# A change to a kernel

A Trainium2 kernel in Tile. Each change is traced through the code before it is run; then its result is given, and at the end why.

## The inputs

From the reference program:

~~~python
D_MODEL = 1024
BATCH = 1
SEQ = 256
DEPTH = 1
MEM_LEN = 256
D_CONV = D_MODEL
CONV_KERNEL = 31
D_SHORT = D_MODEL
SHORT_KERNEL = 3
D_POOL = D_MODEL
POOL_WINDOWS = (2, 4, 8, 16)
N_POOL_GROUPS = 4
POOL_GROUP = D_POOL // N_POOL_GROUPS
N_BRANCHES = 3
D_IN_PROJ = 2 * D_CONV + 3 * D_SHORT + D_POOL + N_BRANCHES * D_MODEL
N_XHEADS = 4
XHEAD_DIM = D_MODEL // N_XHEADS
N_EXPERTS = 32
TOP_K = 4
D_EXPERT = D_MODEL
SWIGLU_LIMIT = 7.0
SWIGLU_ALPHA = 1.702
EXPERT_BLOCK = 128
DEEPNORM_ALPHA = float((2 * DEPTH) ** 0.25)
DEEPNORM_BETA = float((8 * DEPTH) ** -0.25)
LN_EPS = 1e-5
kernel_name = "hybrid_conv_pool_xattn_moe_deepnorm"
~~~

The reference program's inputs, by name, type and shape:

~~~text
x: float32 [1, 256, 1024]
mem: float32 [1, 256, 1024]
mem_ln_g: float32 [1024]
mem_ln_b: float32 [1024]
w_in: float32 [1, 1024, 9216]
b_in: float32 [1, 9216]
conv_a_w: float32 [1, 31, 1024]
conv_a_b: float32 [1, 1024]
ln_a_g: float32 [1, 1024]
ln_a_b: float32 [1, 1024]
w_a_out: float32 [1, 1024, 1024]
b_a_out: float32 [1, 1024]
conv_b_w: float32 [1, 3, 1024]
w_b_out: float32 [1, 1024, 1024]
pool_w: float32 [1, 4, 256, 256]
pool_scale: float32 [1, 1024]
w_mix_out: float32 [1, 1024, 1024]
ln1_g: float32 [1, 1024]
ln1_b: float32 [1, 1024]
w_xq: float32 [1, 1024, 1024]
w_xk: float32 [1, 1024, 1024]
w_xv: float32 [1, 1024, 1024]
w_xo: float32 [1, 1024, 1024]
ln2_g: float32 [1, 1024]
ln2_b: float32 [1, 1024]
router_w: float32 [1, 1024, 32]
router_b: float32 [1, 32]
w_gu: float32 [1, 32, 1024, 2048]
b_gu: float32 [1, 32, 2048]
w_down: float32 [1, 32, 1024, 1024]
b_down: float32 [1, 32, 1024]
ln3_g: float32 [1, 1024]
ln3_b: float32 [1, 1024]
~~~

## The kernel

This version passes the check below. Parts that the changes do not touch are left out, as marked.

~~~python
from contextlib import ExitStack
from collections import deque
import numpy as np
import concourse.bass as bass
import concourse.tile as tile
from concourse import mybir
from concourse.bass import ds
from concourse._compat import with_exitstack
FP = mybir.dt.float32
FR = mybir.dt.float32r
BF = mybir.dt.bfloat16
I32 = mybir.dt.int32
AF = mybir.ActivationFunctionType
OP = mybir.AluOpType
AX = mybir.AxisListType.X
PSUM = bass.MemoryType.PSUM
D = 1024
T = 256
NE = 32
TAPS = 31
CAP = 64
# ... lines 22 to 26 left out
PC = {}
_n = 0
for _name, _w in (("b_in", 72), ("conv_a", 8 * TAPS), ("conv_a_b", 8), ("ln_a_g", 8), ("ln_a_b", 8),
                  ("b_a_out", 8), ("conv_b", 24), ("pool_scale", 8), ("inv", 64), ("mem_g", 8), ("mem_b", 8),
                  ("ln2_g", 8), ("ln2_b", 8), ("router", 256), ("router_b", 32), ("b_gu", 512)):
    PC[_name] = _n
    _n += _w
NPAR = _n
NPAR1 = PC["router"]
NATIVE_IN = (48, 49, 50, 51, 52, 53, 54, 55)
def dense_order():
# ... lines 38 to 46 left out
    for i in range(8):
        o += [("b_out", i), ("in", 56 + i), ("in", 64 + i)]
    o += [("in", 48 + i) for i in range(8)]
    o += [("xk", i) for i in range(8)]
    o += [("a_out", i) for i in range(8)]
    o += [("mix", (kp, h)) for h in range(2) for kp in range(4)]
    o += [("xv", (kp, 1)) for kp in range(4)]
    o += [("xq", i) for i in range(8)]
    o += [("xo", (0, 0)), ("xo", (0, 1)), ("xo", (1, 0)), ("xo", (1, 1)),
          ("xo", (2, 0)), ("xo", (3, 0)), ("xo", (2, 1)), ("xo", (3, 1))]
    return o
# ... lines 58 to 65 stand in the diff
        self._e, self._c, self._k = engine, clock, key
    def __getattr__(self, name):
        f = getattr(self._e, name)
        def call(*args, **kw):
            o = kw.get("out", args[0] if args else None)
            n = 1
            for x in o.shape[1:]:
                n *= x
            if self._k == "pe":
                rate = n / 2400.0
                if name == "transpose":
                    t = rate * 2
                else:
                    t = rate if args[1].dtype == FR else 4 * rate
            else:
                src = kw.get("in_", args[1] if len(args) > 1 else None)
                if name in ("bn_stats", "tensor_reduce"):
                    n = 1
                    for x in src.shape[1:]:
# ... lines 85 to 91 left out
def trunk(ctx, tc, xT, xn, mem, wd, wm, bdn, par, rows, out, upto=None):
    nc = tc.nc
    clock = {"pe": 6.0, "dve": 4.0, "step": 0, "hold": 0}
    ACT, POOL, SP = nc.scalar, nc.gpsimd, nc.sync
    PE, DVE = Paced(nc.tensor, clock, "pe"), Paced(nc.vector, clock, "dve")
    ctx.enter_context(tc.manual_schedule())
    perm = ctx.enter_context(tc.tile_pool(name="perm", bufs=1))
    ringA = ctx.enter_context(tc.tile_pool(name="ringA", bufs=1))
    dense = ExitStack()
    early = ExitStack()
    ep = early.enter_context(tc.tile_pool(name="early", bufs=1, side="right"))
    bp = dense.enter_context(tc.tile_pool(name="big", bufs=1))
    big = {k: None for k in range(9)}
    dp = dense.enter_context(tc.tile_pool(name="dense", bufs=1))
    pp = dense.enter_context(tc.tile_pool(name="dpsum", bufs=1, space=PSUM))
    def slot(k, shape, dt, name):
        return bp.tile(shape, dt, name=name, tag=f"b{k}")
    raw, whi, wlo = {}, {}, {}
    LOOK = 2
    def load(u):
# ... lines 112 to 124 stand in the diff
    load(0)
    SP.dma_start(out=x_raw[:, pieces[1]], in_=xT[:, pieces[1]])
    SP.dma_start(out=x_raw[:, pieces[2]], in_=xT[:, pieces[2]])
    load(1)
    pt = perm.tile([128, NPAR], FP, name="par")
    SP.dma_start(out=pt[:, :NPAR1], in_=par[:, :NPAR1])
    load(2)
    memn = ep.tile([128, 2, D], FP, name="memn", tag="e1")
    SP.dma_start(out=memn, in_=mem.rearrange("(c p) d -> p c d", p=128))
    def pc(name, j, n=1):
        return pt[:, PC[name] + j:PC[name] + j + n]
    jp = dp.tile([128, 128], I32, name="jp", tag="z5")
    POOL.iota(jp, pattern=[[1, 128]], base=0, channel_multiplier=-1)
    ident = perm.tile([128, 128], FP, name="ident")
    DVE.tensor_scalar(ident, jp, 0.0, None, op0=OP.is_equal)
    ones = perm.tile([128, 128], FP, name="ones")
    DVE.memset(ones, 1.0 / D)
    eps = perm.tile([128, 1], FP, name="eps")
    DVE.memset(eps, EPS)
    onesb = perm.tile([128, 128], BF, name="onesb")
    DVE.memset(onesb, 1.0)
    below = perm.tile([128, 128], BF, name="below")
    DVE.tensor_scalar(below, jp, 0.0, None, op0=OP.is_gt)
    slots = perm.tile([128, CAP], FP, name="slots")
    POOL.iota(slots, pattern=[[1, CAP]], base=1, channel_multiplier=0, allow_small_or_imprecise_dtypes=True)
    def split(hi, lo, src):
        ACT.activation(hi, src, AF.Copy)
        DVE.tensor_tensor(lo, src, hi, op=OP.subtract)
# ... lines 153 to 164 left out
    def tmp(name, dt=FP, w=T):
        return dp.tile([128, w], dt, name=name, tag="t1", bufs=6)
    def pd(name="pd"):
        return pp.tile([128, 512], FP, name=name, tag="pd", bufs=5)
    def ptile(name="pt"):
        return pp.tile([128, 512], FP, name=name, tag="pt", bufs=3)
# ... lines 171 to 184 left out
    def mm_tok(u, acc, hi, lo, rw, kp, first, last):
        for c in range(2):
            for k in range(2):
                kk = 2 * kp + k
# ... lines 189 to 210 left out
    def at(key, fn):
        later.setdefault(key, []).append(fn)
    def ln_rows(pool, j, **kw):
        r = pool.tile([128, 2, D], FP, name=f"rows{j}", **kw)
        for a in range(2):
            POOL.dma_start(out=r[:, a, :], in_=rows[2 * j + a:2 * j + a + 1, :].to_broadcast([128, D]))
        return r
    def ln_tiles(n):
        st = perm.tile([128, 2, 2, 6], FP, name=f"st{n}", tag="ln_st")
        mv = perm.tile([128, 2, 2], FP, name=f"mv{n}", tag="ln_mv")
        rs = perm.tile([128, 3, 2], FP, name=f"rs{n}", tag="ln_rs")
        return st, mv, rs
    def ln_part(t, c, h, st):
        DVE.bn_stats(out=st[:, c, h, :], in_=t[:, c, h * 512:(h + 1) * 512])
# ... lines 225 to 233 left out
    def ln_apply(o, t, c, mv, rs, g, b):
        DVE.scalar_tensor_tensor(t[:, c, :], t[:, c, :], mv[:, c, 0:1], g, op0=OP.subtract, op1=OP.mult)
        DVE.scalar_tensor_tensor(o[:, c, :], t[:, c, :], rs[:, 1, c:c + 1], b, op0=OP.mult, op1=OP.add)
    def ln_unit(o, t, c, mv, rs, act):
        if act:
            ACT.activation(o[:, c, :], t[:, c, :], AF.Identity, scale=rs[:, 1, c:c + 1], bias=rs[:, 2, c:c + 1])
        else:
            DVE.tensor_scalar(o[:, c, :], t[:, c, :], mv[:, c, 0:1], rs[:, 1, c:c + 1],
                              op0=OP.subtract, op1=OP.mult)
    def transposed(src, evac):
        for j in range(4):
            p = ptile("tr").rearrange("p (d t) -> p d t", d=2)
            for c in range(2):
                for d in range(2):
                    k = 2 * j + d
                    PE.transpose(p[:, d, c * 128:(c + 1) * 128], src[:, c, k * 128:(k + 1) * 128], ident)
            evac(j, p)
    def mem_norm():
        st, mv, rs = ln_tiles(0)
# ... lines 253 to 258 left out
    def mem_transpose():
        def ev(j, p):
            for d in range(2):
                k = 2 * j + d
                ACT.activation(memT[:, k, :], p[:, d, :], AF.Identity, scale=pc("mem_g", k), bias=pc("mem_b", k))
        transposed(memn, ev)
    upad = [ep.tile([128, TAPS - 1 + T], FP, name=f"u{i}") for i in range(8)]
    for i in range(8):
        POOL.memset(upad[i][:, :TAPS - 1], 0.0)
    def conv_tap(i, k):
        a, w = aconv[:, i, :], pc("conv_a", i * TAPS + k)
        if k == 0:
            DVE.tensor_scalar(a, upad[i][:, 0:T], w, pc("conv_a_b", i), op0=OP.mult, op1=OP.add)
        else:
            DVE.scalar_tensor_tensor(a, upad[i][:, k:k + T], w, a, op0=OP.mult, op1=OP.add)
    def conv_pair(i):
        for k in range(TAPS):
            bgadd(lambda k=k: (conv_tap(i, k), conv_tap(i + 1, k)))
    an_hi = an_lo = None
    csum = {}
    def conv_sum(i):
        if i == 0:
            csum["s"] = perm.tile([128, T], FP, name="csum", tag="lgT")
            DVE.tensor_tensor(csum["s"], aconv[:, 0], aconv[:, 1], op=OP.add)
        else:
            for j in range(2):
# ... lines 285 to 293 stand in the diff
            PE.matmul(box["p"], ones, src(), start=True, stop=True)
        def center():
            for h in range(2):
                s = slice(4 * h, 4 * h + 4)
                DVE.tensor_tensor(aconv[:, s], aconv[:, s], box["p"][:, None, :].to_broadcast([128, 4, T]),
                                  op=OP.subtract)
                ACT.activation(sq[:, s], aconv[:, s], AF.Square)
        def tree():
            DVE.tensor_tensor(sq[:, 0:2], sq[:, 0:2], sq[:, 2:4], op=OP.add)
            DVE.tensor_tensor(sq[:, 4:6], sq[:, 4:6], sq[:, 6:8], op=OP.add)
            DVE.tensor_tensor(sq[:, 0:2], sq[:, 0:2], sq[:, 4:6], op=OP.add)
            DVE.tensor_tensor(sq[:, 0], sq[:, 0], sq[:, 1], op=OP.add)
        def fin():
            std = tmp("std")
            ACT.activation(std, box["p"], AF.Sqrt, bias=eps)
            DVE.reciprocal(std, std)
            box["r"] = std
        def quarter(h):
            s = slice(2 * h, 2 * h + 2)
            DVE.tensor_tensor(aconv[:, s], aconv[:, s], box["r"][:, None, :].to_broadcast([128, 2, T]), op=OP.mult)
            for i in range(2 * h, 2 * h + 2):
                ACT.activation(sq[:, i, :], aconv[:, i, :], AF.Sigmoid, bias=pc("ln_a_b", i), scale=pc("ln_a_g", i))
                DVE.tensor_scalar(aconv[:, i, :], aconv[:, i, :], pc("ln_a_g", i), pc("ln_a_b", i),
                                  op0=OP.mult, op1=OP.add)
        def finish(h):
            s = slice(2 * h, 2 * h + 2)
# ... lines 320 to 336 left out
    def pool_in(c, p):
# ... lines 338 to 343 left out
        src, k, n = cur, 1, 0
        while k < win:
            dst = wpad[1 + n % 2]
            DVE.tensor_tensor(dst[:, :, PADW:], src[:, :, PADW:], src[:, :, PADW - k:PADW - k + T], op=OP.add)
            src, k, n = dst, 2 * k, n + 1
# ... lines 349 to 373 left out
        ACT.activation(t, p, AF.Identity, bias=pc("b_in", 24 + i))
# ... lines 375 to 388 left out
    state = {}
    def ev_q(i, p):
        h, j = divmod(i, 2)
        if j == 0:
            state["q", h] = dp.tile([128, 2, T], FP, name="q", tag=f"z{h % 2}")
        ACT.activation(state["q", h][:, j, :], p, AF.Copy, scale=1.0 / 16.0)
    def scores(h):
        q = state["q", h]
        sp = ptile("sc").rearrange("p (c m) -> p c m", c=2)
        for c in range(2):
            for kd in range(2):
                PE.matmul(sp[:, c, :], q[:, kd, c * 128:(c + 1) * 128], K[:, 2 * h + kd, :],
                          start=(kd == 0), stop=(kd == 1))
        mx = dp.tile([128, 4], FP, name="mx", tag="mx", bufs=2)
        DVE.tensor_reduce(out=mx[:, 0:2], in_=sp, axis=AX, op=OP.max, negate=True)
        pr = dp.tile([128, 2, T], FP, name="pr", tag=f"z{2 + h % 2}")
        for c in range(2):
            ACT.activation(pr[:, c, :], sp[:, c, :], AF.Exp, bias=mx[:, c:c + 1], accum_out=mx[:, 2 + c:3 + c])
        DVE.reciprocal(mx[:, 2:4], mx[:, 2:4])
        for c in range(2):
            DVE.tensor_scalar(pr[:, c, :], pr[:, c, :], mx[:, 2 + c:3 + c], None, op0=OP.mult)
        state["pr", h] = pr
    def prob_t(h):
        p = ptile("prT").rearrange("p (m t) -> p m t", m=2)
        for mc in range(2):
            for c in range(2):
                PE.transpose(p[:, mc, c * 128:(c + 1) * 128], state["pr", h][:, c, mc * 128:(mc + 1) * 128], ident)
        t = dp.tile([128, 2, T], FP, name="prTs", tag=f"z{4 + h % 2}")
        ACT.activation(t, p, AF.Copy)
        state["prT", h] = t
    def pv(h):
        t = state["prT", h]
        p = ptile("pv").rearrange("p (d t) -> p d t", d=2)
        for d in range(2):
            c0 = h * 256 + d * 128
# ... lines 424 to 436 stand in the diff
    def evac(u, kind, arg, p):
        if kind == "in":
            if arg < 8:
                state["pa"] = p
            elif arg < 16:
                i = arg - 8
                sg = sigm(p, arg, tmp("sg"))
                DVE.scalar_tensor_tensor(upad[i][:, TAPS - 1:], state["pa"], pc("b_in", i), sg,
                                         op0=OP.add, op1=OP.mult)
                if i % 2 == 1:
                    conv_pair(i - 1)
# ... lines 448 to 458 left out
            elif arg < 56:
                sigm(p, arg, state["sa"][:, arg - 48, :])
            elif arg < 64:
                sg = sigm(p, arg, tmp("sb"))
# ... lines 463 to 473 left out
        elif kind == "a_out":
            t = tmp("ya")
            DVE.scalar_tensor_tensor(t, p, pc("b_a_out", arg), state["sa"][:, arg, :], op0=OP.add, op1=OP.mult)
            DVE.tensor_tensor(m[:, arg, :], m[:, arg, :], t, op=OP.add)
            split_late(state["m_hi"][:, arg, :], state["m_lo"][:, arg, :], m[:, arg, :])
        elif kind == "xq":
            ev_q(arg, p)
    operand = {"in": lambda: (x_hi, x_lo, x_raw), "xk": lambda: (None, None, memT),
               "b_out": lambda: (bu_hi, bu_lo, None), "a_out": lambda: (an_hi, an_lo, None),
               "xq": lambda: (state["x1_hi"], state["x1_lo"], None)}
    def step(u):
# ... lines 485 to 490 left out
        run_pend()
        if kind in operand:
            p = mm_ch(u, *operand[kind]())
            clock["dve"] = max(clock["dve"], clock["pe"])
            evac(u, kind, arg, p)
        elif kind == "pool":
            mm_pool(u, arg)
        else:
            kp, h = arg
            if kp == 0:
                state["acc", h] = [pd("acc") for _ in range(2)]
# ... lines 502 to 508 stand in the diff
                        ACT.activation(state["V"][:, c, h * 512:(h + 1) * 512], acc[c], AF.Copy)
            else:
                hi, lo = (state["m_hi"], state["m_lo"]) if kind == "mix" else (state["o_hi"], state["o_lo"])
                mm_tok(u, acc, hi, lo, None, kp, kp == 0, kp == 3)
                if kp == 3:
                    if h == 0:
                        state["ln"] = ln_tiles(1 if kind == "mix" else 2)
                    for c in range(2):
                        residual(state["x1"], acc, h, c)
                        ln_part(state["x1"], c, h, state["ln"][0])
        clock["dve"] = max(clock["dve"], clock["pe"] - 3.0)
        for f in later.pop(("post", u), []):
            f()
        run_bg(clock["pe"] + SLACK)
    first = {ka: u for u, ka in enumerate(ORDER)}
    at(("post", first["in", 9]), mem_norm)
    at(("post", first["in", 12]), mem_transpose)
    for h in range(4):
        u = first["xq", 2 * h + 1]
        at(("post", u + 1), lambda h=h: scores(h))
        at(("post", u + 3), lambda h=h: prob_t(h))
        at(("post", u + 4), lambda h=h: pv(h))
    def ln1_tail():
        x1, (st, mv, rs), r = state["x1"], state["ln"], state["rows1"]
        ln_scale(None, st, mv, rs, False)
# ... lines 534 to 544 stand in the diff
        if i == 0:
            split_raw(0)
    split_raw(1)
# ... lines 548 to 613 stand in the diff
        return mq.tile([128, 512], FP, name=name, tag="mi", bufs=2)
    lq = misc("lg")
    for c in range(2):
        PE.transpose(lq[:, c * NE:(c + 1) * NE], lgT[:, c * 128:(c + 1) * 128], ident[:NE, :NE])
    sh = [128, 2, NE]
# ... lines 619 to 657 stand in the diff
    PE.matmul(pq[:, NE:2 * NE], below, selb[:, 1, :], start=False, stop=True)
# ... lines 659 to 682 stand in the diff
                k = 2 * j + d
                n = 0
                for part in (yh, yl):
                    for c in range(2):
# ... lines 687 to 712 stand in the diff
            PE.transpose(hT[:, q].rearrange("p a b -> p (a b)"), hs[:, q * 128:(q + 1) * 128], ident)
        hb = mw.tile([128, 4, 2, CAP], FP, name="hb", tag="hb", bufs=2)
        DVE.tensor_tensor(hb, hT, bias.rearrange("p (q h) -> p q h", h=2)[:, :, :, None]
                          .to_broadcast([128, 4, 2, CAP]), op=OP.add)
        sg = mw.tile([128, 4, CAP], FP, name="sg", tag="sg", bufs=2)
        DVE.tensor_scalar(hb[:, :, 0, :], hb[:, :, 0, :], LIMIT, None, op0=OP.min)
        ACT.activation(sg, hb[:, :, 0, :], AF.Sigmoid, scale=SWISH)
# ... lines 720 to 732 stand in the diff
        return hs
    def evac_y(ys, yp, po):
        ACT.activation(ys[po:po + 64, 0:512], yp[0:64, :], AF.Copy)
        DVE.tensor_copy(out=ys[po:po + 64, 512:1024], in_=yp[64:128, :])
    def hpt():
        return mq.tile([128, 512], FP, name="hp", tag="hp", bufs=2)
# ... lines 739 to 745 stand in the diff
                p = misc("sc")
                PE.matmul(p, GTp[:rows_, c, :], ys[:rows_, h * 512:(h + 1) * 512], start=True, stop=True)
# ... lines 748 to 766 stand in the diff
                p = misc("bd")
                PE.matmul(p, gT[:, c * 128:(c + 1) * 128], bd[:, h * 512:(h + 1) * 512], start=True, stop=True)
                o = acc[:, c, h * 512:(h + 1) * 512]
                DVE.scalar_tensor_tensor(o, o, ALPHA, p, op0=OP.mult, op1=OP.add)
# ... lines 771 to 777 stand in the diff
                ce = nc.values_load(cnt[0:1, ds(e, 1)], **kw)
                for j in range(1, T // CAP):
                    with tc.If(ce > CAP * j):
                        over_block(e, j, wv, bg)
    def over_block(e, j, wv, bg):
        col = mw.tile([128, 20], FP, name="col", tag="col")
        DVE.tensor_scalar(col[:, 0:2], posm[:, :, ds(e, 1)].rearrange("p c e -> p (c e)"), float(-CAP * j), None,
# ... lines 785 to 791 stand in the diff
                          op=OP.is_equal)
        DVE.tensor_tensor(Gg, G, col[:, 2:4][:, :, None].to_broadcast(s3), op=OP.mult)
        xg = mw.tile([128, 8, CAP], FP, name="xgo", tag="act", bufs=2)
        p = misc("xgo").rearrange("p (d t) -> p d t", d=8)
        for k in range(8):
            n = 0
            for part in (yh, yl):
                for c in range(2):
                    PE.matmul(p[:, k, :], part[:, c, k * 128:(k + 1) * 128], G[:, c], start=(n == 0), stop=(n == 3))
                    n += 1
        for k in range(8):
            ACT.activation(xg[:, k, :], p[:, k, :], AF.Identity, scale=pc("ln2_g", k), bias=pc("ln2_b", k))
        p = misc("gto")
        for c in range(2):
            PE.transpose(p[:CAP, c * 128:(c + 1) * 128], Gg[:, c, :], ident)
        GT = mw.tile([CAP, 2, 128], FP, name="GTo", tag="GTo")
        ACT.activation(GT, p[:CAP, :T].rearrange("p (c t) -> p c t", c=2), AF.Copy)
        act = mw.tile([128, 8, CAP], FP, name="act", tag="act", bufs=2)
        def piece(u, k):
            w = new_ys("wo")
            SP.dma_start(out=w, in_=wv[ds(e, 1), u, :, k * 1024:(k + 1) * 1024].rearrange("e p c -> (e p) c"))
# ... lines 813 to 826 stand in the diff
    todo = []
# ... lines 828 to 882 stand in the diff
def row_units(w):
    return {(kp, h): np.ascontiguousarray(
        w[kp * 256:(kp + 1) * 256, h * 512:(h + 1) * 512].reshape(2, 128, 512).transpose(1, 0, 2)).reshape(128, 1024)
        for kp in range(4) for h in range(2)}
def pack(i):
    f = {k: np.asarray(v) for k, v in i.items()}
    x, mem = f["x"][0], f["mem"][0]
    src = {"in": col_units(f["w_in"][0]), "xk": col_units(f["w_xk"][0]), "xq": col_units(f["w_xq"][0]),
           "b_out": col_units(f["w_b_out"][0]), "a_out": col_units(f["w_a_out"][0]),
           "mix": row_units(f["w_mix_out"][0]), "xv": row_units(f["w_xv"][0]), "xo": row_units(f["w_xo"][0])}
    pw = f["pool_w"][0]
    pu = []
    for h in range(2):
        t = [pw[(4 * h + j) // 2].reshape(2, 128, 2, 128)[:, :, j % 2, :].transpose(1, 0, 2) for j in range(4)]
        pu.append(np.stack(t, axis=1).reshape(128, 1024))
# ... lines 898 to 907 stand in the diff
        return w.reshape(taps, 8, 128).transpose(2, 1, 0).reshape(128, 8 * taps)
    inv = np.zeros((4, 16), np.float32)
    for g, w in enumerate(WINS):
        inv[g] = 1.0 / np.minimum(np.arange(16) + 1, w)
    par = np.concatenate([
        col(f["b_in"][0], 72), chw(f["conv_a_w"][0], TAPS), col(f["conv_a_b"][0], 8), col(f["ln_a_g"][0], 8),
        col(f["ln_a_b"][0], 8), col(f["b_a_out"][0], 8), chw(f["conv_b_w"][0], 3), col(f["pool_scale"][0], 8),
        np.broadcast_to(inv.reshape(1, 64), (128, 64)), col(f["mem_ln_g"], 8), col(f["mem_ln_b"], 8),
        col(f["ln2_g"][0], 8), col(f["ln2_b"][0], 8),
        f["router_w"][0].reshape(8, 128, NE).transpose(1, 0, 2).reshape(128, 256),
        np.broadcast_to(f["router_b"][0], (128, NE)),
        f["b_gu"][0].reshape(NE, 2, 2, 4, 128).transpose(4, 0, 2, 3, 1).reshape(128, 512)], axis=1)
    rows = np.stack([f["ln1_g"][0], f["ln1_b"][0], f["ln2_g"][0], f["ln2_b"][0],
                     f["ln3_g"][0], f["ln3_b"][0]])
    return [("xT", xT), ("xn", x), ("mem", mem), ("wd", wd), ("wm", wm), ("bdn", f["b_down"][0]),
            ("par", par), ("rows", rows)]
def kernel(**inputs):
# ... lines 925 to 928 left out
    for name, a in pack(inputs):
        a = np.ascontiguousarray(a)
        arrays[f"in_{name}"] = a
        args.append(nc.dram_tensor(f"in_{name}", a.shape, mybir.dt.from_np(a.dtype), kind="ExternalInput").ap())
    args.append(nc.dram_tensor("out_0", (T, D), FP, kind="ExternalOutput").ap())
# ... lines 934 to 937 left out
~~~

## The check

Each version is built for the chip and then run in the instruction-level simulator with its race detector on. The run must end, and the outputs must be finite and agree with the reference within bounds. A version can fail by a data race, a semaphore race, a deadlock, NaN or inf, wrong values, a read of memory that it has not written, or a refusal by the build. The simulator fills memory that was never written with NaN and refuses most reads of bytes that still belong to an earlier tile. Tile gives a tile its slot at its first write; tiles of one tag take their slots in the order in which the code first writes them, while other ready work may be reordered; a deadlock over slots is found when the kernel is built.

## Change 1, to the kernel above

~~~diff
--- before.py
+++ after.py
@@ -58,8 +58,9 @@
 ORDER = dense_order()
 NU = len(ORDER)
 NATIVE = {u for u, (k, a) in enumerate(ORDER) if k in ("xk", "xv") or (k == "in" and a in NATIVE_IN)}
-RA, RB = 3, 4
-RING_AT = (40, 55, 70)
+RA, RB = 6, 10
+UW = 2048
+RING_AT = tuple(range(28, 28 + 4 * 2 * RA, 4))
 SLACK = 4
 class Paced:
     def __init__(self, engine, clock, key):
@@ -112,13 +113,15 @@
         raw[u] = dp.tile([128, D], FP, name="raw", tag="raw", bufs=3)
         SP.dma_start(out=raw[u], in_=wd[u])
     x_lo = slot(0, [128, 8, T], FR, "x_lo")
-    memT = slot(1, [128, 8, T], FP, "memT")
-    aconv = slot(2, [128, 8, T], FP, "aconv")
-    bu_hi = slot(3, [128, 8, T], FR, "bu_hi")
-    K = slot(4, [128, 8, T], FP, "K")
-    x_hi = slot(6, [128, 8, T], FR, "x_hi")
-    bu_lo = slot(7, [128, 8, T], FR, "bu_lo")
-    pooled = [slot(8, [128, 2, 4, T], FR, "pool0"), slot(5, [128, 2, 4, T], FR, "pool1")]
+    aconv = slot(1, [128, 8, T], FP, "aconv")
+    bu_hi = slot(2, [128, 8, T], FR, "bu_hi")
+    K = slot(3, [128, 8, T], FP, "K")
+    pool1 = slot(4, [128, 2, 4, T], FR, "pool1")
+    x_hi = slot(5, [128, 8, T], FR, "x_hi")
+    bu_lo = slot(6, [128, 8, T], FR, "bu_lo")
+    pool0 = slot(7, [128, 2, 4, T], FR, "pool0")
+    pooled = [pool0, pool1]
+    memT = slot(8, [128, 8, T], FP, "memT")
     x_raw = ep.tile([128, 8, T], FP, name="x_raw")
     pieces = (slice(0, 2), slice(2, 5), slice(5, 8))
     SP.dma_start(out=x_raw[:, pieces[0]], in_=xT[:, pieces[0]])
@@ -285,9 +288,9 @@
                 DVE.tensor_tensor(csum["s"], csum["s"], aconv[:, i + j], op=OP.add)
     def ln_a():
         nonlocal an_hi, an_lo
-        an_hi = slot(6, [128, 8, T], FR, "an_hi")
+        an_hi = slot(5, [128, 8, T], FR, "an_hi")
         an_lo = slot(0, [128, 8, T], FR, "an_lo")
-        sq = slot(3, [128, 8, T], FP, "sq")
+        sq = slot(2, [128, 8, T], FP, "sq")
         box = {}
         def red(src):
             box["p"] = ptile("mean")[:, :T]
@@ -424,13 +427,48 @@
             for mc in range(2):
                 PE.matmul(p[:, d, :], state["V"][:, mc, c0:c0 + 128], t[:, mc, :], start=(mc == 0), stop=(mc == 1))
         split(state["o_hi"][:, 2 * h:2 * h + 2, :], state["o_lo"][:, 2 * h:2 * h + 2, :], p)
+    rw = pt[:, PC["router"]:PC["router"] + 256].rearrange("p (k e) -> p k e", k=8)
+    spare = pt[:, PC["conv_a"]:PC["conv_a"] + 4 * NE].rearrange("p (b a e) -> p b a e", b=2, a=2)
+    swg = spare[:, 0]
+    def router_fold():
+        wb = tmp("wb").rearrange("p (k e) -> p k e", k=8)
+        sh3 = [128, 8, NE]
+        sw = tmp("sw")[:, :2 * NE].rearrange("p (a e) -> p a e", a=2)
+        DVE.tensor_tensor(wb, rw, pc("ln2_b", 0, 8)[:, :, None].to_broadcast(sh3), op=OP.mult)
+        DVE.tensor_tensor(rw, rw, pc("ln2_g", 0, 8)[:, :, None].to_broadcast(sh3), op=OP.mult)
+        for a, src in enumerate((rw, wb)):
+            DVE.tensor_reduce(out=sw[:, a, :], in_=src.rearrange("p k e -> p e k"), axis=AX, op=OP.add)
+        state["sw"] = sw
+    def router_sums():
+        p = ptile("sw")[:, :2 * NE].rearrange("p (a e) -> p a e", a=2)
+        PE.matmul(p, ones, state["sw"], start=True, stop=True)
+        DVE.tensor_scalar(swg[:, 0, :], p[:, 0, :], float(D), None, op0=OP.mult)
+        DVE.scalar_tensor_tensor(swg[:, 1, :], p[:, 1, :], float(D), pc("router_b", 0, NE), op0=OP.mult, op1=OP.add)
+    def router_half(h):
+        x1 = state["x1"]
+        if h == 0:
+            state["lp"] = ptile("lgT")
+        for j in (2 * h, 2 * h + 1):
+            p = ptile("tr").rearrange("p (d t) -> p d t", d=2)
+            for d in range(2):
+                for c in range(2):
+                    k = 2 * j + d
+                    PE.transpose(p[:, d, c * 128:(c + 1) * 128], x1[:, c, k * 128:(k + 1) * 128], ident)
+            t = dp.tile([128, 2, T], FP, name="rT", tag=f"z{j}")
+            ACT.activation(t[:, 0], p[:, 0], AF.Copy)
+            DVE.tensor_copy(out=t[:, 1], in_=p[:, 1])
+            for d in range(2):
+                k = 2 * j + d
+                PE.matmul(state["lp"][:NE, :T], rw[:, k, :], t[:, d], start=(k == 0), stop=(k == 7))
     def residual(base, acc, h, c):
         s = slice(h * 512, (h + 1) * 512)
         DVE.scalar_tensor_tensor(base[:, c, s], base[:, c, s], ALPHA, acc[c], op0=OP.mult, op1=OP.add)
     ring = {}
-    def ring_load(n, pool, tag):
-        ring[n] = pool.tile([128, 4096], FP, name="ring", tag=tag)
-        SP.dma_start(out=ring[n], in_=wm[n])
+    def ring_load(n, pool, tag, parts=1):
+        ring[n] = pool.tile([128, UW], FP, name="ring", tag=tag)
+        w = UW // parts
+        return [lambda i=i: SP.dma_start(out=ring[n][:, i * w:(i + 1) * w], in_=wm[n, :, i * w:(i + 1) * w])
+                for i in range(parts)]
     def sigm(p, arg, o):
         ACT.activation(o, p, AF.Sigmoid, bias=pc("b_in", arg))
         return o
@@ -502,7 +540,7 @@
             acc = state["acc", h]
             if kind == "xv":
                 if arg == (0, 0):
-                    state["V"] = slot(5, [128, 2, D], FP, "V")
+                    state["V"] = slot(4, [128, 2, D], FP, "V")
                 mm_tok(u, acc, None, None, memT, kp, kp == 0, kp == 3)
                 if kp == 3:
                     for c in range(2):
@@ -534,11 +572,14 @@
         for c in range(2):
             ln_apply(x1, x1, c, mv, rs, r[:, 0, :], r[:, 1, :])
     def ln1_transpose():
-        hi = slot(2, [128, 8, T], FR, "x1_hi")
-        lo = slot(3, [128, 8, T], FR, "x1_lo")
+        hi = slot(1, [128, 8, T], FR, "x1_hi")
+        lo = slot(2, [128, 8, T], FR, "x1_lo")
         state["x1_hi"], state["x1_lo"] = hi, lo
         transposed(state["x1"], lambda j, p: split(hi[:, 2 * j:2 * j + 2, :], lo[:, 2 * j:2 * j + 2, :], p))
     at(("post", first["mix", (3, 1)]), ln1_tail)
+    at(("post", first["mix", (1, 0)]), router_fold)
+    at(("post", first["mix", (3, 0)]), router_sums)
+    at(("post", first["xo", (2, 1)]), lambda: router_half(0))
     at(("post", first["xq", 0] - 1), ln1_transpose)
     for i, s in enumerate(pieces):
         split(x_hi[:, s], x_lo[:, s], x_raw[:, s])
@@ -548,66 +589,59 @@
     for u in range(NU):
         kind, arg = ORDER[u]
         if u in RING_AT:
-            n = RING_AT.index(u)
-            ring_load(n, ringA, f"ra{n}")
+            n, i = divmod(RING_AT.index(u), 2)
+            if i == 0:
+                halves = ring_load(n, ringA, f"ra{n}", 2)
+            halves[i]()
         if u == 12:
             SP.dma_start(out=pt[:, NPAR1:], in_=par[:, NPAR1:])
         if (kind, arg) == ("in", 40):
             m = ep.tile([128, 8, T], FP, name="m", tag="e1")
         if (kind, arg) == ("in", 48):
-            state["sa"] = slot(8, [128, 8, T], FP, "sa")
+            state["sa"] = slot(7, [128, 8, T], FP, "sa")
         if (kind, arg) == ("a_out", 0):
             flush_bg()
-            state["m_hi"] = slot(3, [128, 8, T], FR, "m_hi")
-            state["m_lo"] = slot(7, [128, 8, T], FR, "m_lo")
+            state["m_hi"] = slot(2, [128, 8, T], FR, "m_hi")
+            state["m_lo"] = slot(6, [128, 8, T], FR, "m_lo")
         if (kind, arg) == ("mix", (0, 0)):
             early.close()
             mp = ctx.enter_context(tc.tile_pool(name="moep", bufs=1, side="right", reuse_waits="tile"))
-            state["x1"] = slot(8, [128, 2, D], FP, "x1")
+            state["x1"] = slot(7, [128, 2, D], FP, "x1")
             POOL.dma_start(out=state["x1"], in_=xn.rearrange("(c p) d -> p c d", p=128))
             state["rows1"] = ln_rows(bp, 0, tag="b0")
         if (kind, arg) == ("xq", 0):
-            state["o_hi"] = slot(6, [128, 8, T], FR, "o_hi")
-            state["o_lo"] = slot(7, [128, 8, T], FR, "o_lo")
+            state["rows2"] = ln_rows(bp, 1, tag="b8")
+            state["o_hi"] = slot(5, [128, 8, T], FR, "o_hi")
+            state["o_lo"] = slot(6, [128, 8, T], FR, "o_lo")
         step(u)
     acc = mp.tile([128, 2, D], FP, name="acc")
     yh = mp.tile([128, 2, D], FR, name="yh")
     yl = mp.tile([128, 2, D], FR, name="yl")
     x1, (st, mv, rs) = state["x1"], state["ln"]
     ln_scale(None, st, mv, rs, True)
+    router_half(1)
+    lgT = perm.tile([NE, T], FP, name="lgT", tag="lgT")
+    ACT.activation(lgT, state["lp"][:NE, :T], AF.Copy)
+    ln_unit(acc, x1, 1, mv, rs, True)
+    lbase = spare[:, 1]
     for c in range(2):
-        ln_unit(acc, x1, c, mv, rs, c == 1)
-    x2T = [dp.tile([128, 4, T], FP, name="x2T", tag="raw", bufs=3) for _ in range(2)]
-    def ev_x2(j, p):
-        for d in range(2):
-            k = 2 * j + d
-            o = x2T[k // 4][:, k % 4, :]
-            if d == 0:
-                ACT.activation(o, p[:, d, :], AF.Identity, scale=pc("ln2_g", k), bias=pc("ln2_b", k))
-            else:
-                DVE.tensor_scalar(o, p[:, d, :], pc("ln2_g", k), pc("ln2_b", k), op0=OP.mult, op1=OP.add)
-    transposed(acc, ev_x2)
-    rw = pt[:, PC["router"]:PC["router"] + 256].rearrange("p (k e) -> p k e", k=8)
-    lp = pd("lgT")
-    for k in range(8):
-        PE.matmul(lp[:NE, :T], rw[:, k, :], x2T[k // 4][:, k % 4, :], start=(k == 0), stop=(k == 7))
-    lgT = perm.tile([NE, T], FP, name="lgT", tag="lgT")
-    ACT.activation(lgT, lp[:NE, :T], AF.Copy)
+        DVE.scalar_tensor_tensor(lbase[:, c, :], swg[:, 0, :], rs[:, 2, c:c + 1], swg[:, 1, :], op0=OP.mult, op1=OP.add)
+    ln_unit(acc, x1, 0, mv, rs, False)
     for c in range(2):
         split(yh[:, c, :], yl[:, c, :], acc[:, c, :])
+    r2 = state["rows2"]
     dense.close()
     ringB = ctx.enter_context(tc.tile_pool(name="ringB", bufs=1, reuse_waits="tile"))
     mw = ctx.enter_context(tc.tile_pool(name="moew", bufs=1, reuse_waits="tile"))
     mq = ctx.enter_context(tc.tile_pool(name="mpsum", bufs=1, space=PSUM, reuse_waits="tile"))
     NR = RA + RB
-    NW = NE * 6
+    NW = NE * 12
     def fetch(n):
         if n < NW and n not in ring:
             k = n % NR
-            if k < RA:
-                ring_load(n, ringA, f"ra{k}")
-            else:
-                ring_load(n, ringB, f"rb{k - RA}")
+            pool, tag = (ringA, f"ra{k}") if k < RA else (ringB, f"rb{k - RA}")
+            for f in ring_load(n, pool, tag, 2 if n == NW - 1 else 1):
+                f()
     for n in range(NR):
         fetch(n)
     def misc(name="mi"):
@@ -619,39 +653,41 @@
     def rt(name, dt=FP, shape=None):
         return mw.tile(shape or sh, dt, name=name)
     lg = rt("lg")
-    DVE.tensor_tensor(lg, lq[:, :2 * NE].rearrange("p (c e) -> p c e", c=2),
-                      pc("router_b", 0, NE)[:, None, :].to_broadcast(sh), op=OP.add)
+    for c in range(2):
+        DVE.scalar_tensor_tensor(lg[:, c, :], lq[:, c * NE:(c + 1) * NE], rs[:, 1, c:c + 1], lbase[:, c, :],
+                                 op0=OP.mult, op1=OP.add)
     m8 = rt("m8", shape=[128, 2, 8])
     for c in range(2):
         DVE.max(out=m8[:, c, :], in_=lg[:, c, :])
-    ngm = rt("ngm", shape=[128, 2])
-    DVE.tensor_scalar(ngm, m8[:, :, 0], -1.0, None, op0=OP.mult)
-    ex = rt("ex")
-    for c in range(2):
-        ACT.activation(ex[:, c, :], lg[:, c, :], AF.Exp, bias=ngm[:, c:c + 1])
     v4 = m8[:, :, 3:4].to_broadcast(sh)
-    gt = rt("gt")
-    DVE.tensor_tensor(gt, lg, v4, op=OP.is_gt)
     PADE = 16
     eqp = [rt(f"eq{i}", shape=[128, 2, PADE + NE]) for i in range(3)]
     for t in eqp:
         POOL.memset(t[:, :, :PADE], 0.0)
     eq = eqp[0][:, :, PADE:]
     DVE.tensor_tensor(eq, lg, v4, op=OP.is_equal)
+    gt = rt("gt")
+    DVE.tensor_tensor(gt, lg, v4, op=OP.is_gt)
+    ngm = rt("ngm", shape=[128, 2])
+    left = rt("left", shape=[128, 2])
+    between = [lambda: DVE.tensor_scalar(ngm, m8[:, :, 0], -1.0, None, op0=OP.mult),
+               lambda: DVE.tensor_reduce(out=left, in_=gt, axis=AX, op=OP.add),
+               lambda: None,
+               lambda: DVE.tensor_scalar(left, left, -1.0, 4.0, op0=OP.mult, op1=OP.add), lambda: None]
     src, k, n = eqp[0], 1, 0
     while k < NE:
         dst = eqp[1 + n % 2]
         DVE.tensor_tensor(dst[:, :, PADE:], src[:, :, PADE:], src[:, :, PADE - k:PADE - k + NE], op=OP.add)
+        between[n]()
         src, k, n = dst, 2 * k, n + 1
-    left = rt("left", shape=[128, 2])
-    DVE.tensor_reduce(out=left, in_=gt, axis=AX, op=OP.add)
-    DVE.tensor_scalar(left, left, -1.0, 4.0, op0=OP.mult, op1=OP.add)
+    ex = rt("ex")
+    for c in range(2):
+        ACT.activation(ex[:, c, :], lg[:, c, :], AF.Exp, bias=ngm[:, c:c + 1])
     sel = rt("sel")
     DVE.tensor_tensor(sel, src[:, :, PADE:], left[:, :, None].to_broadcast(sh), op=OP.is_le)
     DVE.tensor_tensor(sel, sel, eq, op=OP.mult)
-    DVE.tensor_tensor(sel, sel, gt, op=OP.add)
     selb = rt("selb", BF)
-    DVE.tensor_copy(out=selb, in_=sel)
+    DVE.tensor_tensor(selb, sel, gt, op=OP.add)
     pq = misc("pos")
     PE.matmul(pq[:, 0:NE], below, selb[:, 0, :], start=True, stop=True)
     PE.matmul(pq[:, NE:2 * NE], onesb, selb[:, 0, :], start=True, stop=False)
@@ -659,24 +695,28 @@
     PE.matmul(pq[:, 2 * NE:3 * NE], onesb, selb[:, 0, :], start=True, stop=False)
     PE.matmul(pq[:, 2 * NE:3 * NE], onesb, selb[:, 1, :], start=False, stop=True)
     posm = rt("posm")
-    DVE.scalar_tensor_tensor(posm, pq[:, :2 * NE].rearrange("p (c e) -> p c e", c=2), 1.0, sel,
+    DVE.scalar_tensor_tensor(posm, pq[:, :2 * NE].rearrange("p (c e) -> p c e", c=2), 1.0, selb,
                              op0=OP.add, op1=OP.mult)
     gates = rt("gates")
-    DVE.tensor_tensor(ex, ex, sel, op=OP.mult)
-    DVE.tensor_reduce(out=left, in_=ex, axis=AX, op=OP.add)
-    DVE.reciprocal(left, left)
-    DVE.tensor_tensor(gates, ex, left[:, :, None].to_broadcast(sh), op=OP.mult)
     cnt = rt("cnt", I32, [1, NE + 1])
-    DVE.tensor_copy(out=cnt[:, :NE], in_=pq[0:1, 2 * NE:3 * NE])
-    cmx = rt("cmx", FP, [1, 1])
-    DVE.tensor_reduce(out=cmx, in_=pq[0:1, 2 * NE:3 * NE], axis=AX, op=OP.max)
-    DVE.tensor_copy(out=cnt[:, NE:], in_=cmx)
+    cmx = rt("cmx", FP, [1, NE])
+    def finish_routing():
+        DVE.tensor_copy(out=cmx, in_=pq[0:1, 2 * NE:3 * NE])
+        DVE.tensor_tensor(ex, ex, selb, op=OP.mult)
+        DVE.tensor_reduce(out=left, in_=ex, axis=AX, op=OP.add)
+        DVE.reciprocal(left, left)
+        DVE.tensor_tensor(gates, ex, left[:, :, None].to_broadcast(sh), op=OP.mult)
+        DVE.tensor_copy(out=cnt[:, :NE], in_=cmx)
+        DVE.tensor_reduce(out=cmx[:, 0:1], in_=cmx, axis=AX, op=OP.max)
+        DVE.tensor_copy(out=cnt[:, NE:], in_=cmx[:, 0:1])
     def gather(g):
         G = mw.tile([128, 2, 4, CAP], FR, name="G", tag="G", bufs=2)
         s4 = [128, 2, 4, CAP]
         DVE.tensor_tensor(G, posm[:, :, 4 * g:4 * g + 4][:, :, :, None].to_broadcast(s4),
                           slots[:, None, None, :].to_broadcast(s4), op=OP.is_equal)
-        xg = mw.tile([128, 8, 4 * CAP], FP, name="xg", tag="xg", bufs=2)
+        if g == 0:
+            finish_routing()
+        xg = [mw.tile([128, 8, 2 * CAP], FP, name="xg", tag="xg", bufs=3) for _ in range(2)]
         for j in range(4):
             p = misc("xgp").rearrange("p (d t) -> p d t", d=2)
             for d in range(2):
@@ -687,26 +727,31 @@
                         PE.matmul(p[:, d, :], part[:, c, k * 128:(k + 1) * 128],
                                   G[:, c].rearrange("p a b -> p (a b)"), start=(n == 0), stop=(n == 3))
                         n += 1
-            for d in range(2):
-                k = 2 * j + d
-                ACT.activation(xg[:, k, :], p[:, d, :], AF.Identity, scale=pc("ln2_g", k), bias=pc("ln2_b", k))
+            for a in range(2):
+                for d in range(2):
+                    k = 2 * j + d
+                    i, o = p[:, d, a * 128:(a + 1) * 128], xg[a][:, k, :]
+                    if a == 0:
+                        ACT.activation(o, i, AF.Identity, scale=pc("ln2_g", k), bias=pc("ln2_b", k))
+                    else:
+                        DVE.tensor_scalar(o, i, pc("ln2_g", k), pc("ln2_b", k), op0=OP.mult, op1=OP.add)
+        return xg, G
+    def spread(g, G):
+        s4 = [128, 2, 4, CAP]
         Gg = mw.tile(s4, FP, name="Gg", tag="Gg")
         DVE.tensor_tensor(Gg, G, gates[:, :, 4 * g:4 * g + 4][:, :, :, None].to_broadcast(s4), op=OP.mult)
-        gts = []
         p = misc("gtp").rearrange("p (a c t) -> p a c t", a=2, c=2)
         for a in range(2):
             for c in range(2):
                 PE.transpose(p[:, a, c, :], Gg[:, c, 2 * a:2 * a + 2, :].rearrange("p a b -> p (a b)"), ident)
         GT = mw.tile([128, 2, 2, 128], FP, name="GT", tag="GT", bufs=2)
         ACT.activation(GT, p, AF.Copy)
-        return xg, GT
-    def up_half(hp, xs, w, kh, ks, base):
+        return GT
+    def up_part(hp, xs, w, ks):
         wv = w.rearrange("p (k h c) -> p k h c", h=2, c=512)
-        for k in ks:
-            kk = kh * 4 + k
+        for i, kk in enumerate(ks):
             for h in range(2):
-                PE.matmul(hp[64 * h:64 * h + 64, :], xs(kk), wv[:, k - base, h, :],
-                          start=(kk == 0), stop=(kk == 7))
+                PE.matmul(hp[64 * h:64 * h + 64, :], xs(kk), wv[:, i, h, :], start=(kk == 0), stop=(kk == 7))
     def act_half(hs, bias, act, b):
         hT = mq.tile([128, 4, 2, CAP], FP, name="hT", tag="hT", bufs=2)
         for q in range(4):
@@ -720,13 +765,11 @@
         DVE.tensor_scalar(hb[:, :, 1, :], hb[:, :, 1, :], LIMIT, -LIMIT, op0=OP.min, op1=OP.max)
         DVE.scalar_tensor_tensor(hb[:, :, 1, :], hb[:, :, 1, :], 1.0, hb[:, :, 0, :], op0=OP.add, op1=OP.mult)
         DVE.tensor_tensor(act[:, 4 * b:4 * b + 4, :], hb[:, :, 1, :], sg, op=OP.mult)
-    def down(yp, act, w, j, ks, base):
+    def down(yp, act, w, fs):
         wv = w.rearrange("p (k h c) -> p k h c", h=2, c=512)
-        for k in ks:
-            f = 4 * j + k
+        for i, f in enumerate(fs):
             for h in range(2):
-                PE.matmul(yp[64 * h:64 * h + 64, :], act[:, f, :], wv[:, k - base, h, :],
-                          start=(f == 0), stop=(f == 7))
+                PE.matmul(yp[64 * h:64 * h + 64, :], act[:, f, :], wv[:, i, h, :], start=(f == 0), stop=(f == 7))
     def evac_h(hp):
         hs = mw.tile([128, 512], FP, name="hs", tag="hs", bufs=2)
         ACT.activation(hs, hp, AF.Copy)
@@ -739,7 +782,7 @@
     def ypt():
         return mq.tile([128, 512], FP, name="yp", tag="yp", bufs=2)
     def new_ys(name="ys"):
-        return mw.tile([128, D], FP, name=name, tag="ys", bufs=2)
+        return mw.tile([128, D], FP, name=name, tag="ys")
     def scatter(GTp, ys, rows_):
         for c in range(2):
             for h in range(2):
@@ -748,19 +791,16 @@
                 o = acc[:, c, h * 512:(h + 1) * 512]
                 DVE.tensor_tensor(o, o, p, op=OP.add)
     groups = {0: gather(0)}
-    r2 = [new_ys("r2") for _ in range(2)]
-    for a in range(2):
-        POOL.dma_start(out=r2[a], in_=rows[2 + a:3 + a, :].to_broadcast([128, D]))
+    for c in range(2):
+        for a in range(2):
+            POOL.tensor_tensor(acc[:, c, :], acc[:, c, :], r2[:, a, :], op=OP.add if a else OP.mult)
+    bd = mw.tile([NE, D], FP, name="bd", tag="ys")
+    POOL.dma_start(out=bd, in_=bdn)
     def acc_init():
-        for a in range(2):
-            for c in range(2):
-                DVE.tensor_tensor(acc[:, c, :], acc[:, c, :], r2[a], op=OP.mult if a == 0 else OP.add)
-        bd = mw.tile([NE, D], FP, name="bd", tag="ys", bufs=2)
-        POOL.dma_start(out=bd, in_=bdn)
         gp = misc("gT")
         for c in range(2):
             PE.transpose(gp[:NE, c * 128:(c + 1) * 128], gates[:, c, :], ident)
-        gT = lgT
+        gT = perm.tile([NE, T], FP, name="gT", tag="lgT")
         ACT.activation(gT, gp[:NE, :T], AF.Copy)
         for c in range(2):
             for h in range(2):
@@ -771,7 +811,7 @@
     def overflow():
         kw = dict(min_val=0, max_val=T, skip_runtime_bounds_check_because="a count of tokens")
         top = nc.values_load(cnt[0:1, NE:NE + 1], **kw)
-        wv = wm.rearrange("(e u) p c -> e u p c", u=6)
+        wv = wm.rearrange("(e u) p c -> e u p c", u=12)
         bg = pt[:, PC["b_gu"]:PC["b_gu"] + 512].rearrange("p (e n) -> p e n", e=NE)
         with tc.If(top > CAP):
             with tc.For_i(0, NE, 1) as e:
@@ -785,7 +825,7 @@
                           op0=OP.add)
         DVE.tensor_copy(out=col[:, 2:4], in_=gates[:, :, ds(e, 1)].rearrange("p c e -> p (c e)"))
         DVE.tensor_copy(out=col[:, 4:20], in_=bg[:, ds(e, 1), :].rearrange("p e n -> p (e n)"))
-        G = mw.tile([128, 2, CAP], FR, name="G", tag="G", bufs=2)
+        G = mw.tile([128, 2, CAP], FR, name="Go", tag="Go")
         Gg = mw.tile([128, 2, CAP], FP, name="Gg", tag="Gg")
         s3 = [128, 2, CAP]
         DVE.tensor_tensor(G, col[:, 0:2][:, :, None].to_broadcast(s3), slots[:, None, :].to_broadcast(s3),
@@ -813,14 +853,12 @@
             return w
         for b in range(2):
             hp = hpt()
-            for kh in range(2):
-                for k in range(4):
-                    up_half(hp, lambda kk: xg[:, kk, :], piece(2 * b + kh, k), kh, [k], k)
+            for k in range(8):
+                up_part(hp, lambda kk: xg[:, kk, :], piece(4 * b + k // 2, k % 2), [k])
             act_half(evac_h(hp), col[:, 4 + 8 * b:12 + 8 * b], act, b)
         yp = ypt()
-        for f in range(2):
-            for k in range(4):
-                down(yp, act, piece(4 + f, k), f, [k], k)
+        for f in range(8):
+            down(yp, act, piece(8 + f // 2, f % 2), [f])
         ys = new_ys("yo")
         evac_y(ys, yp, 0)
         scatter(GT, ys, CAP)
@@ -828,55 +866,75 @@
     ys = None
     for e in range(NE):
         g, i = divmod(e, 4)
+        n0 = 12 * e
         if e == NE // 2:
             for f in todo:
                 f()
             todo = []
             overflow()
-        xg, GT = groups[g]
-        xs = lambda kk: xg[:, kk, i * CAP:(i + 1) * CAP]
+        xgs, G = groups[g]
+        xs = lambda kk: xgs[i // 2][:, kk, (i % 2) * CAP:(i % 2 + 1) * CAP]
         act = mw.tile([128, 8, CAP], FP, name="act", tag="act", bufs=2)
         hp0, hp1 = hpt(), hpt()
-        n0 = 6 * e
-        for kh in range(2):
-            up_half(hp0, xs, ring[n0 + kh], kh, range(4), 0)
-            fetch(n0 + kh + NR)
+        def up(hp, b, q):
+            n = n0 + 4 * b + q
+            up_part(hp, xs, ring[n], (2 * q, 2 * q + 1))
+            fetch(n + NR)
+        def dn(q):
+            n = n0 + 8 + q
+            down(yp, act, ring[n], (2 * q, 2 * q + 1))
+            fetch(n + NR)
+        for q in range(4):
+            up(hp0, 0, q)
         hs0 = evac_h(hp0)
-        up_half(hp1, xs, ring[n0 + 2], 0, range(4), 0)
-        fetch(n0 + 2 + NR)
+        if i == 0:
+            GT = spread(g, G)
+        up(hp1, 1, 0)
+        up(hp1, 1, 1)
         act_half(hs0, pc("b_gu", e * 16, 8), act, 0)
-        up_half(hp1, xs, ring[n0 + 3], 1, range(4), 0)
-        fetch(n0 + 3 + NR)
+        up(hp1, 1, 2)
+        up(hp1, 1, 3)
         hs1 = evac_h(hp1)
         yp = ypt()
-        down(yp, act, ring[n0 + 4], 0, range(0, 2), 0)
+        dn(0)
         act_half(hs1, pc("b_gu", e * 16 + 8, 8), act, 1)
-        down(yp, act, ring[n0 + 4], 0, range(2, 4), 0)
-        fetch(n0 + 4 + NR)
+        dn(1)
         if e == 0:
             acc_init()
         for f in todo:
             f()
         todo = []
-        if i == 2 and g + 1 < NE // 4:
+        if i == 3 and g + 1 < NE // 4:
             groups[g + 1] = gather(g + 1)
-        down(yp, act, ring[n0 + 5], 1, range(4), 0)
-        fetch(n0 + 5 + NR)
+        if e == NE - 1:
+            last = [[hpt() if c else misc("last") for h in range(2)] for c in range(2)]
+            for c in range(2):
+                for h in range(2):
+                    PE.matmul(last[c][h], ident, acc[:, c, h * 512:(h + 1) * 512], start=True, stop=False)
+        dn(2)
+        dn(3)
         if e % 2 == 0:
             ys = new_ys()
         evac_y(ys, yp, 64 * (e % 2))
-        if e % 2 == 1:
+        if e % 2 == 1 and e < NE - 1:
             todo.append(lambda GT=GT, ys=ys, a=i // 2: scatter(GT[:, a], ys, 128))
-    for f in todo:
-        f()
-    r3 = ln_rows(mw, 2, tag="xg", bufs=2)
+    r3 = [mw.tile([128, D], FP, name="rows3", tag="xg", bufs=3) for _ in range(2)]
+    for a in range(2):
+        POOL.dma_start(out=r3[a], in_=rows[4 + a:5 + a, :].to_broadcast([128, D]))
     st, mv, rs = ln_tiles(3)
     for c in range(2):
         for h in range(2):
-            ln_part(acc, c, h, st)
+            p = last[c][h]
+            PE.matmul(p, GT[:, 1, c, :], ys[:, h * 512:(h + 1) * 512], start=False, stop=True)
+            DVE.bn_stats(out=st[:, c, h, :], in_=p)
         ln_scale(c, st, mv, rs, False)
-        ln_apply(acc, acc, c, mv, rs, r3[:, 0, :], r3[:, 1, :])
-        SP.dma_start(out=out[c * 128:(c + 1) * 128, :], in_=acc[:, c, :])
+    for c in range(2):
+        for h in range(2):
+            s = slice(h * 512, (h + 1) * 512)
+            o = acc[:, c, s]
+            DVE.scalar_tensor_tensor(o, last[c][h], mv[:, c, 0:1], r3[0][:, s], op0=OP.subtract, op1=OP.mult)
+            DVE.scalar_tensor_tensor(o, o, rs[:, 1, c:c + 1], r3[1][:, s], op0=OP.mult, op1=OP.add)
+            SP.dma_start(out=out[c * 128:(c + 1) * 128, s], in_=o)
 def col_units(w):
     n = w.shape[1] // 128
     return np.asarray(w).reshape(8, 128, n, 128).transpose(2, 1, 0, 3).reshape(n, 128, 1024)
@@ -898,10 +956,10 @@
     src["pool"] = pu
     wd = np.stack([src[k][a] for k, a in ORDER])
     xT = np.ascontiguousarray(x.T.reshape(8, 128, T).transpose(1, 0, 2))
-    gu = f["w_gu"][0].reshape(NE, 2, 4, 128, 2, 2, 512)
-    gu = gu.transpose(0, 5, 1, 3, 2, 4, 6).reshape(NE, 4, 128, 4096)
-    dn = f["w_down"][0].reshape(NE, 2, 4, 128, 1024).transpose(0, 1, 3, 2, 4).reshape(NE, 2, 128, 4096)
-    wm = np.concatenate([gu, dn], axis=1).reshape(NE * 6, 128, 4096)
+    gu = f["w_gu"][0].reshape(NE, 4, 2, 128, 2, 2, 512)
+    gu = gu.transpose(0, 5, 1, 3, 2, 4, 6).reshape(NE, 8, 128, UW)
+    dn = f["w_down"][0].reshape(NE, 4, 2, 128, 1024).transpose(0, 1, 3, 2, 4).reshape(NE, 4, 128, UW)
+    wm = np.concatenate([gu, dn], axis=1).reshape(NE * 12, 128, UW)
     def col(v, n):
         return np.asarray(v).reshape(n, 128).T
     def chw(w, taps):
~~~

### Trace

1. Hunks in order.
 - Constants: RA 6, RB 10, UW 2048, 12 ring points.
 - Slots b0..b8 renumbered; memT moves to b8.
 - ln_a slots renumbered.
 - New `router_fold`, `router_sums`, `router_half` (tags t1, pt, z0..z3; spare columns of `pt`); `ring_load` returns closures.
 - V to b4, x1_hi/x1_lo to b1/b2, three new `at` hooks.
 - Main loop: ring halves, rows2 in b8; logits from raw x1; `dense.close()`; ringB of ten 8 KiB slots.
 - Routing reordered; `cmx` widened; `finish_routing`.
 - `gather` splits xg (3 slots of 4 KiB); `spread` is new.
 - `up_part`/`down` take index lists; `ys` has one slot.
 - r2 applied on POOL after `dense.close()`; bd in tag ys; gT a new tile.
 - over_block: u=12, tag Go.
 - Expert loop on 12 units; `last` banks; tail reads PSUM.
 - Packing in 2048-wide units.

2. Ring points: `range(28, 28 + 48, 4)` gives 28, 32, ..., 72, which is 12 entries. `divmod(idx, 2)` gives n=0..5, two halves each, so ring[0..5] fill ra0..ra5. `fetch` for n in 0..15 skips the six present and loads n=6..15 into rb0..rb9. Expert e=31 uses units 372..383; a fetch with n+16 >= 384 is skipped. Refetch of n+16 follows the reads of unit n in code. Closed by `if n < NW and n not in ring`.

3. Packing: w_gu's 1024 rows split as (4, 2, 128), columns as (2, 2, 512) = (h, b, c). The transpose `(0, 5, 1, 3, 2, 4, 6)` gives e, b, q, p, k, h, c, so unit 4b+q holds rows of kk=2q, 2q+1. `up` uses `n0 + 4 * b + q` and `(2 * q, 2 * q + 1)`: agreed. Down unit 8+q holds f=2q, 2q+1. In over_block, `piece(4 * b + k // 2, k % 2)` takes 1024 of 2048 columns: k=7, b=1 gives u=7, columns 1024..2047. Agreed.

4. Slots: the map is 2→1, 3→2, 4→3, 5→4, 6→5, 7→6, 8→7, 1→8. an_hi (5), sq (2), V (4), m_hi/m_lo (2, 6), x1 (7), o_hi/o_lo (5, 6) and x1_hi/lo (1, 2) all follow it. rows2 takes b8 at xq 0; memT's printed last readers are the xv steps, which end just before. Both are 8192 bytes.

5. Do the spare columns still serve the conv? `spare` covers 128 of conv_a's 248 columns. Its first write is in `router_sums` after mix (3,0). The conv taps are flushed at `("a_out", 0)` by `flush_bg()`, which is earlier. The in-place fold of `rw` follows the load at u=12, and over_block reads ln2_g and b_gu, not rw.

6. Logit algebra: rw' = g·w. `ones` holds 1/D, so the matmul times D gives S = Σg·w, and the second sum gives Σb·w + router_b. The logit is rstd·(x1·rw') + S·rs[:,2] + the second sum. rs[:,2] serves as the bias beside scale rs[:,1] in `ln_unit`, so it is −mean·rstd; `ln_scale(..., True)` precedes its use. Its body is left out, though the passing code's ACT branch already reads rs[:,2] after the same call.

7. Is x1 ready for `router_half(0)`? It reads columns 0..511. The order ends xo (2,0), (3,0), (2,1), (3,1), and the h=0 residual is made at (3,0). The hook after (2,1) comes later. Half 1 comes after the loop. `lp` holds one of three pt banks while the other two rotate; lp's group is open across transposes, but these lie in other banks. The Trainium skill's page "PSUM — Partial Sum Buffer" limits a first matmul's clearing to its own bank. Tags z0..z3 were q and pr, last read in scores and prob_t, finished after xo (1,0) at the latest.

8. Routing: k=1,2,4,8,16 gives n=0..4, five entries in `between`. `left` is reduced at n=1, after gt, and mapped at n=3. selb is 0 or 1 exactly in bf16. cmx is written by the copy; cnt reads it before `cmx[:, 0:1]` receives its own maximum, which exists only after all 32 inputs are read. pq's readers all precede the gather's second misc tile: two mi slots, lq's first, then pq's.

9. xg: gather(1) at e=3 asks for two slots of three. The third is free, and the next was xgs[0], last read at i=1. At i=3 the ups are already issued. G has two slots and `spread` reads the current one at i=0. GT has two; the scatter of e=4g+3 runs at e=4g+4, after the new GT took the other slot. No cycle.

10. ys with one slot: bd is read in `acc_init` at e=0, before `new_ys()` at the end of e=0. The pair 0/1 is scattered at e=2 before the new tile at the end of e=2. At e=16 todo runs before `overflow()`, so the wo and yo tiles find the slot free. gT's first write follows the transposes that read lgT.

11. Tail: at e=31 `last` takes both mi and both hp banks. hp0 and hp1 have been evacuated by `evac_h`, todo is empty and no later misc or hpt exists. acc includes the scatter of 28/29 (done at e=30). The identity matmul opens each bank, and GT[:,1] with ys closes it. ys rows 0..63 come from e=30 and 64..127 from e=31. VectorE may read PSUM with one PSUM tensor input, which "PSUM — Partial Sum Buffer" allows; r3 is in SBUF. ACT and DVE reading one xgp bank are serialised by Tile's bank tracking.

12. Space after `dense.close()`, bytes: printed perm 8128; ringA 49152; ringB 81920; mp 24576; mw: routing 3232, G 4096, xg 12288, Gg 2048, GT 4096, hb 4096, sg 2048, hs 4096, act 4096, ys 4096, col 96, Go 512, GTo 1024, making 45824. The total is 209600. "SBUF — State Buffer" puts the usable part near 208 KiB, so about 3,200 bytes remain. Perm tiles in left-out lines could shrink this.

13. r2 after the close: `dense.close()` ends bp, whose b8 holds rows2. If ringB starts where big began, rb8 covers offset 65536..73727, the same bytes as b8. `fetch(14)` is written before `POOL.tensor_tensor(acc[:, c, :], acc[:, c, :], r2[:, a, :], ...)`. Does the ring load overwrite r2? Tile makes one release per tile that depends on all its accessors, generated after tracing, so the POOL reads count. With `reuse_waits="tile"`, the load of unit 14 then waits for the four POOL reads.

14. Does that wait form a cycle? SP would stand at unit 14, with 15 behind it. The POOL reads need acc from `ln_unit`, its readers in `split`, and POOL's earlier memsets into mw tiles. None needs unit 14 or 15; gather(0) uses no weights. Expert 0's units 0..11 are issued earlier. No cycle, on that reading of the release. How the builder treats a tile used after its pool's close is not otherwise shown, so this stays the open risk.

15. Weighing: indices, slot lifetimes, algebra and banks close. No fault is certain. The riskiest access is the POOL read of r2 after `dense.close()`, closed by releases that depend on all accessors; next is the narrow space. The forecast is that the version passes; if not, a stale read of r2 is likeliest.

Verdict before the run: it passes the check (chance of passing: 68 in 100).

### Result

The version passed the check.

## Why change 1 passed

A near version deadlocked:

~~~text
DeadlockException: Deadlock detected!
Tile G_6657 (needed by I-6632, BassTileConditionalBlock from kernel.py::816) is waiting for a slot of tag 'G' (without tag= or offset=, a tile's tag is its name) of pool 'moew' (bufs=2); only 1 of that tag's slots is held (by G_6543), but this control-flow block can't start until as many are free as its body uses.
If the tiles on a line above must be live at the same time, raise bufs= for their tag or give some of them another tag.
  line 992, in kernel: with tile.TileContext(nc) as tc:
~~~

From that version to this one:

~~~diff
--- before.py
+++ after.py
@@ -629,5 +629,5 @@
     ln_unit(acc, x1, 0, mv, rs, False)
     for c in range(2):
-        ACT.activation(yh[:, c, :], acc[:, c, :], AF.Copy)
+        split(yh[:, c, :], yl[:, c, :], acc[:, c, :])
     r2 = state["rows2"]
     dense.close()
@@ -826,5 +826,5 @@
         DVE.tensor_copy(out=col[:, 2:4], in_=gates[:, :, ds(e, 1)].rearrange("p c e -> p (c e)"))
         DVE.tensor_copy(out=col[:, 4:20], in_=bg[:, ds(e, 1), :].rearrange("p e n -> p (e n)"))
-        G = mw.tile([128, 2, CAP], FR, name="G", tag="G", bufs=2)
+        G = mw.tile([128, 2, CAP], FR, name="Go", tag="Go")
         Gg = mw.tile([128, 2, CAP], FP, name="Gg", tag="Gg")
         s3 = [128, 2, CAP]
~~~

`gather(g + 1)` now runs at `i == 3`, and the product `Gg` moved out of `gather` into `spread`, called at `i == 0` after `hs0 = evac_h(hp0)`. At e = 16, `overflow()` therefore runs between `gather(4)` (e = 15) and `spread(4, G)`, so group 4's `G` is still to be read. In the older kernel `gather` formed `Gg` itself, right after the matmuls, so `G` had no reader left by `overflow()`.

The near version kept `over_block`'s tile on the shared line `tag="G", bufs=2`. Its message says one slot is held by G_6543 and that the block cannot start until as many are free as its body uses. G_6543 is likely group 4's tile, and the body likely needs both slots, since `over_block` is traced for j = 1, 2, 3. The reader that would free the slot stands behind the block: a cycle. The deciding rule, free slots before a control-flow block starts, comes from the message.

`name="Go", tag="Go"` gives the body its own slot, and the held `G` no longer matters. The other differing line, `split(yh[:, c, :], yl[:, c, :], acc[:, c, :])`, does not touch tag `G`.

On a chip. No chip run of this version is shown, and a pass in the simulator leaves that open.

The trace in hindsight. Step 9 came nearest: it noted that `spread` reads `G` at i = 0, but not that `overflow()` comes first at e = 16. Step 10 tested the block's `ys` slot only; `Go` was listed and sized but its need was never tested.

Step 9 is false in "the scatter of e=4g+3 runs at e=4g+4, after the new GT took the other slot": e = 15's scatter is run from `todo` before `overflow()` and before `spread(4, G)`, and e = 31 queues none. The conclusion survives.

Recounted, step 12's 209600 bytes hold for the printed tiles, with about 3,200 spare. The pass settles for this build and simulator the doubts on space and on `r2` after `dense.close()`. Step 6's sign of `rs[:,2]` rested on left-out lines.

To carry over. When a tile's last read is moved past a control-flow block, check every tag that the block's body shares with it: under this builder the block starts only when as many of such a tag's slots are free as the tiles made in its body use.
